# A change to a kernel

A Trainium2 kernel in Tile. Each change is traced through the code before it is run; then its result is given, and at the end why.

## The inputs

From the reference program:

~~~python
D_MODEL = 1024
BATCH = 1
SEQ = 2048
DEPTH = 1
HEAD_DIM = 64
FOX_HEADS = 8
SB_HEADS = 4
POOL_GROUPS = 4
POOL_WINDOWS = (2, 4, 8, 16)
POOL_GROUP_DIM = 64
FOX_W = FOX_HEADS * HEAD_DIM
SB_W = SB_HEADS * HEAD_DIM
POOL_W = POOL_GROUPS * POOL_GROUP_DIM
D_MIX = FOX_W + POOL_W + SB_W
Q_BLOCK = 128
EPS = 1e-6
NEG = -1e30
IN_SPLITS = (
    FOX_W, FOX_W, FOX_W, FOX_W,
    FOX_HEADS,
    POOL_W, POOL_W,
    SB_W, SB_W, SB_W, SB_W,
)
D_IN = sum(IN_SPLITS)
kernel_name = "hybrid_fox_pool_stickbreak_parallel_heads"
_drawn_inputs = setup_inputs
def setup_inputs(seed: int = 0) -> dict:
    key = jax.random.key(seed)
    ks = jax.random.split(key, 10)
    x = jax.random.normal(ks[0], (BATCH, SEQ, D_MODEL), jnp.float32)
    norm_g = 1.0 + 0.02 * jax.random.normal(ks[1], (DEPTH, D_MODEL), jnp.float32)
    w_in = jax.random.normal(ks[2], (DEPTH, D_MODEL, D_IN), jnp.float32) * D_MODEL ** -0.5
    b_f = jax.random.uniform(ks[3], (DEPTH, FOX_HEADS), jnp.float32, 1.0, 4.0)
    q_norm_g = 1.0 + 0.02 * jax.random.normal(ks[4], (DEPTH, HEAD_DIM), jnp.float32)
    k_norm_g = 1.0 + 0.02 * jax.random.normal(ks[5], (DEPTH, HEAD_DIM), jnp.float32)
    w_pool = jax.random.normal(ks[6], (DEPTH, POOL_GROUPS, POOL_GROUP_DIM, POOL_GROUP_DIM), jnp.float32) * POOL_GROUP_DIM ** -0.5
    pool_scale = 1.0 + 0.02 * jax.random.normal(ks[7], (DEPTH, POOL_W), jnp.float32)
    w_out = jax.random.normal(ks[8], (DEPTH, D_MIX, D_MODEL), jnp.float32) * D_MIX ** -0.5
    return {"x": x, "norm_g": norm_g, "w_in": w_in, "b_f": b_f, "q_norm_g": q_norm_g,
            "k_norm_g": k_norm_g, "w_pool": w_pool, "pool_scale": pool_scale, "w_out": w_out}
def setup_inputs(seed=0):
    import zlib
    import numpy as np
    out = dict(_drawn_inputs(seed))
    spreads = {}
    factors = {'norm_g': 5.034, 'q_norm_g': 8.0, 'k_norm_g': 8.0, 'pool_scale': 8.0}
    for name, (base, spread) in spreads.items():
        noise = np.random.default_rng([zlib.crc32(name.encode()), seed]).standard_normal(out[name].shape)
        drawn = base * np.exp(spread * noise) if base else spread * noise
        out[name] = __import__('jax').numpy.asarray(drawn.astype(out[name].dtype))
    for name, factor in factors.items():
        out[name] = (out[name] * factor).astype(out[name].dtype)
    return out
~~~

## The kernel

This version passes the check below. Parts that the changes do not touch are left out, as marked.

~~~python
import math
from contextlib import ExitStack
import concourse.bass as bass
import concourse.tile as tile
from concourse import mybir
from concourse._compat import with_exitstack
from concourse.masks import make_identity
F32 = mybir.dt.float32
F16 = mybir.dt.float16
BF16 = mybir.dt.bfloat16
AF = mybir.ActivationFunctionType
ALU = mybir.AluOpType
AX = mybir.AxisListType
PSUM = bass.MemoryType.PSUM
DRAM = bass.MemoryType.DRAM
P = 128
KT = 8
D = 1024
HD = 64
NH = 4
# ... lines 21 to 23 left out
QS = 4096.0
PS = 16384.0
NEG = -2.0 ** 120
LB = 5
LEAD = 10
DEPTH = 3
TB = 5
PB = 5
# ... lines 32 to 34 left out
SHI = "sv"
SLO = "gg"
SA = "v"
LX = 3
PAT = [9, 9, 10, 10, 11, 11, 12, 12, 13, 13, 14, 14, 15, 15, 15, 15]
XTRA = 32
# ... lines 41 to 46 stand in the diff
QTB = 3
WINDOWS = (2, 4, 8, 16)
@with_exitstack
def hybrid(ctx: ExitStack, tc, xN, w_in, w_out, ng, b_f, qg, kg, w_pool, p_scale, bt_cur, bt_prev, bt_first, out):
    nc = tc.nc
    v, s, g, t, sy = nc.vector, nc.scalar, nc.gpsimd, nc.tensor, nc.sync
    S = xN.shape[0]
    NT = S // P
    CH = min(1024, S)
    const = ctx.enter_context(tc.tile_pool(name="const", bufs=1))
    wpl = ctx.enter_context(tc.tile_pool(name="wpl", bufs=KT))
    big = ctx.enter_context(tc.tile_pool(name="big", bufs=1))
    xp = ctx.enter_context(tc.tile_pool(name="xp", bufs=2))
    at = ctx.enter_context(tc.tile_pool(name="at", bufs=2))
    sm = ctx.enter_context(tc.tile_pool(name="sm", bufs=3))
    pj = ctx.enter_context(tc.tile_pool(name="pj", bufs=3, space=PSUM))
    ps = ctx.enter_context(tc.tile_pool(name="ps", bufs=2, space=PSUM))
    po = ctx.enter_context(tc.tile_pool(name="po", bufs=1, space=PSUM))
    def pick(pattern, k):
        return {"v": v, "g": g, "s": s}[pattern[k % len(pattern)]]
    dr = ctx.enter_context(tc.tile_pool(name="dr", bufs=1, space=DRAM))
    mix = [dr.tile([P, D], F32, name=f"mix{j}", tag=f"mix{j}") for j in range(NT)]
    gat = [dr.tile([P, D], F32, name=f"gat{j}", tag=f"gat{j}") for j in range(NT)]
    xTd = [dr.tile([P, 2, KT, P], F16, name=f"xTd{j}", tag=f"xTd{j}") for j in range(NT)]
    cd = [dr.tile([8, P], F32, name=f"cd{j}", tag=f"cd{j}") for j in range(NT)]
    s.preload_act_table_set("natural_log_exp_and_others")
    ident = const.tile([P, P], F32, name="ident")
    make_identity(nc, ident)
    ones = const.tile([P, P], F32, name="ones")
    g.memset(ones, 1.0)
    tri = const.tile([P, P], F32, name="tri")
    g.affine_select(tri, ones, [[-1, P]], ALU.is_ge, 0.0, base=0, channel_multiplier=1)
    id16 = const.tile([P, P], BF16, name="id16")
    g.tensor_copy(id16, ident)
    zero = at.tile([P, P], BF16, name="zero", tag="oa")
    g.memset(zero, 0.0)
    cmask = const.tile([P, P], BF16, name="cmask")
    g.affine_select(cmask, zero, [[1, P]], ALU.is_ge, NEG, base=0, channel_multiplier=-1)
    ngt = const.tile([P, KT], F32, name="ngt")
# ... lines 86 to 107 stand in the diff
    g.memset(nsum, 0.0)
    def rsqrt(y, a, n, tag):
        l_ = sm.tile([P, n], F32, name=f"l_{tag}", tag=f"rs{n}")
        s.activation(l_, a, AF.Ln)
        s.activation(y, l_, AF.Exp, scale=-0.5)
# ... lines 113 to 117 left out
    class Weights:
        def __init__(self, name, src, c0, widths, gains):
            self.name, self.src, self.c0, self.widths, self.gains = name, src, c0, widths, gains
            self.n = sum(widths)
            self.fa = const.tile([P, KT * len(widths)], F32, name=f"fa{name}")
        def raw(self, kt, a, what):
            c = self.c0 + sum(self.widths[:a])
            wr = xp.tile([P, self.widths[a]], F32, name=f"{what}{self.name}_{kt}_{a}", tag="raw", bufs=LX)
            sy.dma_start(wr, self.src[kt * P:(kt + 1) * P, c:c + self.widths[a]])
            return wr
        def measure(self, kt):
            for a, n in enumerate(self.widths):
                wr = self.raw(kt, a, "wm")
                junk = at.tile([P, n], BF16, name=f"jk{self.name}_{kt}_{a}", tag="pp", bufs=PB)
                acc = self.fa[:, a * KT + kt:a * KT + kt + 1]
                s.activation(junk, wr, AF.Square, scale=ngt[:, kt:kt + 1] if self.gains else 1.0, accum_out=acc)
        def scale(self):
            nm = self.name
            fs = sm.tile([P, 2], F32, name=f"fs{nm}", tag="fs", bufs=1)
            g.memset(fs, 0.0)
            v.tensor_reduce(fs[:, 0:1], self.fa, AX.X, ALU.add)
            pb = pj.tile([P, 512], F32, name=f"pb{nm}", tag="pj")
            t.matmul(pb[:, 0:2], ones, fs, start=True, stop=True)
            sw = const.tile([P, 1], F32, name=f"sw{nm}")
            s.activation(sw, pb[:, 0:1], AF.Ln, bias=tiny[:, 0:1])
            s.activation(sw, sw, AF.Exp, scale=-0.5)
            v.tensor_scalar(sw, sw, WS, None, ALU.mult, ALU.bypass)
            iw = const.tile([P, 1], F32, name=f"iw{nm}")
            v.reciprocal(iw, sw)
            ks = const.tile([P, KT], F32, name=f"ks{nm}")
            if self.gains:
                v.tensor_scalar(iw, iw, 1.0 / HS, None, ALU.mult, ALU.bypass)
                v.tensor_scalar(ks, ngt, sw[:, 0:1], None, ALU.mult, ALU.bypass)
# ... lines 151 to 157 stand in the diff
                for a, n in enumerate(self.widths):
                    wr = self.raw(kt, a, "wr")
                    wt = into(kt, a)
                    sc = self.ks[:, kt:kt + 1]
                    s.activation(wt[:, 0, :], wr, AF.Copy, scale=sc)
# ... lines 163 to 180 stand in the diff
                junk = at.tile([P, n], BF16, name=f"jh_{kt}", tag="pp", bufs=PB)
                if kt % 2:
# ... lines 183 to 188 stand in the diff
    def project(psum, x, w, a, c0, n):
        for kt in range(KT):
            wt = w.w[kt][a]
# ... lines 192 to 203 stand in the diff
        v.tensor_scalar(ssq, ssq, 1.0 / D, EPS, ALU.mult, ALU.add)
        r = sm.tile([P, 1], F32, name=f"r{j}", tag="r")
        rsqrt(r, ssq, 1, f"x{j}")
        v.tensor_scalar(r, r, HS, None, ALU.mult, ALU.bypass)
        return transpose_rows(xn, r, f"x{j}", j)
    def transpose_rows(src, scale, tag, park=None):
# ... lines 210 to 216 stand in the diff
    def load_x(j, ph):
        x = xp.tile([P, 2, KT, P], F16, name=f"xT{ph}{j}", tag="xT", bufs=2)
        s.dma_start(x, xTd[j])
        return x
    def chunks(base):
        c0 = base
        while c0 < S:
            e = min(S, (c0 // CH + 1) * CH)
            yield c0, e
            c0 = e
    def scores(h, qT, Kc, c0, c1_, tag, mask):
        sp = ps.tile([P, 1024], F32, name=f"sp{tag}", tag="sp")
        off = c0 % CH
        b = c0
        while b < c1_:
            e = min(c1_, (b // 512 + 1) * 512)
            m_ = mask and b == c0
            for a in range(2):
                t.matmul(sp[:, b - c0 + off:e - c0 + off], qT[:, a * NH + h, :], Kc[b // 512][:, h, b % 512:b % 512 + e - b], start=(a == 0), stop=(a == 1 and not m_))
            if m_:
                t.matmul(sp[:, off:off + P], id16, cmask, start=False, stop=True)
            b = e
        return sp[:, off:off + c1_ - c0]
    def split_t(p32, n, tag, hi_eng, lo_eng):
        pp = at.tile([P, 2 * CH], F16, name=f"pp{tag}", tag="pp", bufs=PB)
        hi, lo = pp[:, 0:n], pp[:, n:2 * n]
        if hi_eng is s:
            s.copy(hi, p32)
# ... lines 245 to 247 left out
        tt = at.tile([P, 2 * CH // P, P], F16, name=f"tt{tag}", tag="tt", bufs=TB)
        sy.dma_start_transpose(tt[:, :2 * n // P, :], pp[:, :2 * n])
        return tt
    def pv(o, h, parts, Vc):
        first = True
        for n_, (c0, c1_, tt) in enumerate(parts):
            nb = (c1_ - c0) // P
            for b in range(nb):
                jj = c0 // P + b
                vt = Vc[jj // 4][:, jj % 4, h, :]
                last = n_ == len(parts) - 1 and b == nb - 1
                t.matmul(o[:, 0:P], tt[:, b, :], vt, start=first, stop=False)
                t.matmul(o[:, 0:HD], tt[:, nb + b, :], vt[:, 0:HD], start=False, stop=last)
                first = False
    def heads(ap):
        return ap.rearrange("p (h d) -> p h d", h=NH)
    def stacks(tag, j, qsrc, ksrc, sc, Kc):
        qs = at.tile([P, 2, NH, P], F16, name=f"qs{tag}", tag="qs", bufs=QB)
        ks = at.tile([P, NH, P], F16, name=f"ks{tag}", tag="ks")
        qh, ql = qs[:, 0, :, 0:HD], qs[:, 0, :, HD:P]
        pairs16(ks[:, :, 0:HD], ks[:, :, HD:P], heads(ksrc), sc)
        pairs16(qh, ql, heads(qsrc), sc)
        v.tensor_copy(qs[:, 1, :, HD:P], qh)
        v.tensor_copy(qs[:, 1, :, 0:HD], ql)
        qT = at.tile([P, 2 * NH, P], F16, name=f"qT{tag}", tag="qT", bufs=QTB)
        if j % 4 == 3:
            Kc[j // 4] = big.tile([P, NH, 512], F16, name=f"K{tag}", tag="K", bufs=KB)
        o_ = (j % 4) * P
        sy.dma_start_transpose(Kc[j // 4][:, :, o_:o_ + P], ks.rearrange("p h d -> p (h d)"))
        sy.dma_start_transpose(qT, qs.rearrange("p a h d -> p (a h d)"))
        return qT
    def values(ph, i, j, Vc, src):
        if i % 4 == 0:
            Vc[j // 4] = big.tile([P, 4, NH, P], F16, name=f"V{ph}_{i}", tag="V", bufs=VB)
# ... lines 282 to 288 stand in the diff
        def __init__(self, ph, w, cols):
            self.ph, self.w, self.cols = ph, w, cols
            self.first = ph == "a"
# ... lines 292 to 297 stand in the diff
            self.negc = big.tile([P, NH, S], F32, name=f"negc{ph}", tag="aux")
            iw = self.w.iw
            self.i2 = const.tile([P, 1], F32, name=f"i2{ph}")
            v.tensor_scalar(self.i2, iw, iw[:, 0:1], 1.0 / HD, ALU.mult, ALU.mult)
            self.iq = const.tile([P, 1], F32, name=f"iq{ph}")
            v.tensor_scalar(self.iq, iw, QS, None, ALU.mult, ALU.bypass)
            self.iv = const.tile([P, 1], F32, name=f"iv{ph}")
            v.tensor_scalar(self.iv, iw, WS, None, ALU.mult, ALU.bypass)
        def x(self, i):
            j = NT - 1 - i
            return make_x(j) if self.first else load_x(j, self.ph)
        def forget(self, i, j, x, cff):
# ... lines 310 to 315 stand in the diff
            s.activation(e, u, AF.Abs)
            s.activation(e, e, AF.Exp, scale=-1.0)
            w1 = sm.tile([P, 8], F32, name=f"w1{i}", tag="w1")
            v.tensor_scalar(w1, e, 1.0, None, ALU.add, ALU.bypass)
            lw = sm.tile([P, 8], F32, name=f"lw{i}", tag="lw")
            s.activation(lw, w1, AF.Ln)
            v.scalar_tensor_tensor(w1, w1, 1.0, e, ALU.subtract, ALU.subtract)
            v.tensor_tensor(lw, lw, w1, ALU.subtract)
            v.tensor_scalar(u, u, -1.0, 0.0, ALU.mult, ALU.max)
# ... lines 325 to 331 stand in the diff
            v.tensor_tensor(nsum, nsum, nl, ALU.add)
            cn = sm.tile([P, 8], F32, name=f"cn{i}", tag="cn")
            v.tensor_copy(cn, pf[:, 64:72])
            return pf, cn
        def rows(self, i, j, pf, cn):
            t.transpose(pf[0:8, 128:256], cn, ident)
# ... lines 338 to 354 stand in the diff
            v.tensor_reduce(ss, qn.rearrange("p (h d) -> p h d", d=HD), AX.X, ALU.add)
            v.tensor_scalar(ss, ss, self.i2[:, 0:1], EPS, ALU.mult, ALU.add)
            f = sm.tile([P, 8], F32, name=f"f{ph}_{i}", tag="f")
            rsqrt(f, ss, 8, f"qk{ph}_{i}")
            v.tensor_scalar(f, f, self.iq[:, 0:1], None, ALU.mult, ALU.bypass)
# ... lines 360 to 378 stand in the diff
            qT = self.ctx[i]
            cs = list(chunks(j * P))
            n_ = len(cs)
            mm = sm.tile([P, 2], F32, name=f"mm{ph}_{i}_{h}", tag="mm")
            ls = []
            for a, (c0, c1_) in enumerate(cs):
                tag = f"{ph}_{i}_{h}_{a}"
                sp = scores(h, qT, self.Kc, c0, c1_, tag, a == 0)
                lt = at.tile([P, CH], F32, name=f"L{tag}", tag="L", bufs=LB)
                lt = lt[:, :c1_ - c0]
                v.tensor_tensor_reduce(lt, sp, negc[:, h, c0:c1_], c1[:, 0:1], 4 * NEG if a == 0 else mm[:, a - 1:a],
                                       ALU.add, ALU.max, mm[:, a:a + 1])
                ls.append(lt)
            nm = sm.tile([P, 1], F32, name=f"nm{ph}_{i}_{h}", tag="nm")
            v.tensor_scalar(nm, mm[:, n_ - 1:n_], -1.0, math.log(PS), ALU.mult, ALU.add)
            la = sm.tile([P, 2], F32, name=f"la{ph}_{i}_{h}", tag="la")
            parts = []
            for a, (c0, c1_) in enumerate(cs):
                s.activation(ls[a], ls[a], AF.Exp, bias=nm[:, 0:1], accum_out=la[:, a:a + 1])
                tt = split_t(ls[a], c1_ - c0, f"{ph}_{i}_{h}_{a}", pick(FHIA if ph == "a" else FHIB, h + a), pick(FLO, h + a))
                parts.append((c0, c1_, tt))
            if n_ == 2:
                v.tensor_tensor(la[:, 0:1], la[:, 0:1], la[:, 1:2], ALU.add)
            rl = sm.tile([P, 1], F32, name=f"rl{ph}_{i}_{h}", tag="rl", bufs=6)
            v.reciprocal(rl, la[:, 0:1])
            v.tensor_tensor(rl, rl, self.iv, ALU.mult)
            return parts, rl
        def pv(self, i, h, parts, rl):
            j = NT - 1 - i
            if h == 0:
                self.om = at.tile([P, 256], F32, name=f"om{self.ph}_{i}", tag="om")
            self.finish(self.om, h, parts, rl, f"{self.ph}_{i}_{h}")
            if h == NH - 1:
                c = self.col
                s.dma_start(mix[j][:, c:c + 256], self.om)
        def finish(self, om, h, parts, scale, tag):
            o = po.tile([P, 512], F32, name=f"o{tag}", tag="o")
            pv(o, h, parts, self.Vc)
            oa = at.tile([P, HD], F32, name=f"oa{tag}", tag="oa")
            s.activation(oa, o[:, 0:HD], AF.Copy, scale=scale[:, 0:1])
            v.scalar_tensor_tensor(om[:, h * HD:(h + 1) * HD], o[:, HD:P], scale[:, 0:1], oa, ALU.mult, ALU.add)
# ... lines 420 to 426 stand in the diff
            iw = self.w.iw
            self.Kc = {}
            self.c2 = const.tile([P, 1], F32, name="c2")
            v.tensor_scalar(self.c2, iw, iw[:, 0:1], WS * WS / 8.0, ALU.mult, ALU.mult)
            self.nc2 = const.tile([P, 1], F32, name="nc2")
            v.tensor_scalar(self.nc2, self.c2, -1.0, None, ALU.mult, ALU.bypass)
            self.io = const.tile([P, 1], F32, name="io")
            v.tensor_scalar(self.io, iw, WS / PS, None, ALU.mult, ALU.bypass)
        def proj(self, i, x):
# ... lines 436 to 445 stand in the diff
        def qk(self, i, h):
            j = NT - 1 - i
            qT = self.ctx[i]
            parts = []
            rprev = None
            for a, (c0, c1_) in enumerate(chunks(j * P)):
                tag = f"s_{i}_{h}_{a}"
                n = c1_ - c0
                sp = scores(h, qT, self.Kc, c0, c1_, tag, False)
                beta = at.tile([P, CH], F32, name=f"be{tag}", tag="L", bufs=LB)
                s.activation(beta[:, :n], sp, AF.Sigmoid, scale=self.c2[:, 0:1])
                rr = at.tile([P, CH + 1], F32, name=f"rr{tag}", tag="L", bufs=LB)
                gg = rr[:, 1:n + 1]
                s.activation(gg, sp, AF.Sigmoid, scale=self.nc2[:, 0:1])
# ... lines 460 to 462 left out
                if rprev is None:
# ... lines 464 to 468 left out
                v.tensor_tensor_scan(gg, gg, gg, init, ALU.mult, ALU.bypass)
# ... lines 470 to 472 left out
                parts.append((c0, c1_, tt))
            return parts, self.io
    class Pool:
        ph = "p"
# ... lines 477 to 479 left out
        def x(self, i):
            return load_x(NT - 1 - i, "p")
        def start(self):
            iw = self.w.iw
            btc = at.tile([P, 4, P], F32, name="btc", tag="L", bufs=LB)
            btp = at.tile([P, 4, P], F32, name="btp", tag="L", bufs=LB)
            self.btf = at.tile([P, 4, P], F32, name="btf", tag="L", bufs=LB)
            self.b16c = self.aux[:, 8192:8704].rearrange("p (a b) -> p a b", a=4)
            self.b16p = self.aux[:, 8704:9216].rearrange("p (a b) -> p a b", a=4)
            self.wpt = self.aux[:, 9216:9728].bitcast(F32).rearrange("p (a b) -> p a b", a=2)
            self.pst = self.aux[:, 9728:10240].bitcast(F32)
# ... lines 491 to 496 left out
            for k in range(4):
                o_ = (k % 2) * HD
                s.dma_start(self.wpt[o_:o_ + HD, k // 2, o_:o_ + HD], w_pool[k])
            s.dma_start(self.pst, p_scale.partition_broadcast(P))
            v.tensor_scalar(self.pst, self.pst, iw[:, 0:1], WS, ALU.mult, ALU.mult)
        def proj(self, i, x):
            w = self.w
            j = NT - 1 - i
            pp = pj.tile([P, 512], F32, name=f"pp_{i}", tag="pj")
            n = 0
            for _ in project(pp, x, w, 0, 0, 512):
                n += 1
                if i > 0 and n == 3:
                    self.pool(i - 1)
                elif i > 0 and n == 6:
                    self.mixp(i - 1)
                yield
            o_ = 10240 + 512 * (i % 3)
            pxh, pxl = self.aux[:, o_:o_ + 256], self.aux[:, o_ + 256:o_ + 512]
            pairs16(pxh, pxl, pp[:, 0:256], 1.0 / WS)
            pxf = None
            if i == 0:
                pxf = at.tile([P, 256], F32, name="pxf", tag="qn", bufs=QNB)
                s.activation(pxf, pp[:, 0:256], AF.Copy, scale=1.0 / WS)
            keep_gate("p", i, j, pp[:, 256:512], w.iw, 512)
            self.px[i] = (pxh, pxl, pxf)
        def pool(self, i):
            pxh, pxl, pxf = self.px[i]
            pw = pj.tile([P, 512], F32, name=f"pw_{i}", tag="pj")
            for k in range(4):
                o_ = (k % 2) * HD
                dst = pw[o_:o_ + HD, (k // 2) * P:(k // 2) * P + P]
                kc = slice(k * HD, (k + 1) * HD)
                if i == 0:
                    t.matmul(dst, pxf[:, kc], self.btf[:, k, :], start=True, stop=True)
                else:
                    t.matmul(dst, pxh[:, kc], self.b16c[:, k, :], start=True, stop=False)
# ... lines 534 to 540 stand in the diff
            pws = self.pws
            py = pj.tile([P, 512], F32, name=f"py_{i}", tag="pj")
            for k in range(2):
                t.matmul(py[:, k * P:(k + 1) * P], pws[:, k * P:(k + 1) * P], self.wpt[:, k, :], start=True, stop=True)
            ym = at.tile([P, 256], F32, name=f"ym_{i}", tag="om")
            v.tensor_tensor(ym, py[:, 0:256], self.pst, ALU.mult)
            s.dma_start(mix[j][:, 512:768], ym)
    class Out:
        ph = "o"
# ... lines 550 to 554 left out
        def x(self, i):
            j = NT - 1 - i
            mt = xp.tile([P, D], F32, name=f"mt_{i}", tag="raw", bufs=LX)
            s.dma_start(mt, mix[j])
            gt = at.tile([P, D], F32, name=f"go_{i}", tag="L", bufs=LB)
            s.dma_start(gt, gat[j])
            sg = at.tile([P, D], F32, name=f"sg_{i}", tag="L", bufs=LB)
            s.activation(sg, gt, AF.Sigmoid)
            g.tensor_tensor(mt, mt, gt, ALU.mult)
            mx = sm.tile([P, 1], F32, name=f"mx_{i}", tag="mx")
            v.tensor_tensor(mt, mt, sg, ALU.mult)
            v.tensor_reduce(mx, mt, AX.X, ALU.max, apply_absolute_value=True)
            v.tensor_scalar(mx, mx, 1e-30, None, ALU.max, ALU.bypass)
            inv = sm.tile([P, 1], F32, name=f"inv_{i}", tag="inv")
            v.reciprocal(inv, mx)
            v.tensor_scalar(inv, inv, WS, None, ALU.mult, ALU.bypass)
            un = sm.tile([P, 1], F32, name=f"un_{i}", tag="un", bufs=4)
            v.reciprocal(un, inv)
            v.tensor_tensor(un, un, self.w.iw, ALU.mult)
            self.sc[i] = un
            return transpose_rows(mt, inv, f"m{i}")
        def proj(self, i, x):
            j = NT - 1 - i
# ... lines 578 to 586 stand in the diff
                v.scalar_tensor_tensor(xn[:, c], pr, un[:, 0:1], xn[:, c], ALU.mult, ALU.add)
            sy.dma_start(out[j * P:(j + 1) * P, :], xn)
    ws = [Weights("a", w_in, 0, [1024, 8], True), Weights("b", w_in, 1032, [1024], True),
# ... lines 590 to 596 stand in the diff
            phases[3].aux = aux
# ... lines 598 to 604 stand in the diff
    for i in range(NT):
        units.append((2, i))
        units += [(3, p) for p in range(NT) if PAT[p] == i * 16 // NT]
    units += [(4, i) for i in range(NT)]
    at_seg = [0]
    for n, i in units:
        at_seg.append(at_seg[-1] + SEG[n])
    xs = {}
    made = [0]
    def need_x(u):
        while made[0] <= min(u, len(units) - 1):
            n, i = units[made[0]]
            xs[made[0]] = phases[n].x(i)
            made[0] += 1
    def projections():
        for u, (n, i) in enumerate(units):
            need_x(u + 1)
            if i == 0:
                phases[n].start()
            yield from phases[n].proj(i, xs.pop(u))
            if i == NT - 1 and n != 2 and n + 1 < len(phases):
# ... lines 626 to 635 stand in the diff
        while done[0] <= k:
            if next(stream, 0) == 0:
                done[0] = 1 << 30
                return
            done[0] += 1
    pending = []
    def drain(n):
        while len(pending) > n:
            ph_, i_, h_, parts, sc = pending.pop(0)
# ... lines 645 to 654 stand in the diff
        for k, (n, i) in enumerate(plan):
            ph = phases[n]
            base = max(done_at[k], goal[k - 1] if k else done_at[0] + LEAD0)
            advance(base)
            for h in range(NH):
                pending.append((ph, i, h, *ph.qk(i, h)))
                advance(base + (goal[k] - base) * (h + 1) // NH)
                drain(DEPTH)
            ph.ctx.pop(i)
            for m, kt in jobs.get((n, i), ()):
                if kt < KT:
# ... lines 666 to 672 stand in the diff
    cur = np.zeros((P, 4, P), np.float32)
    prev = np.zeros((P, 4, P), np.float32)
    first = np.zeros((P, 4, P), np.float32)
    for k, w in enumerate(WINDOWS):
        for q in range(P):
# ... lines 678 to 682 left out
            for a in range(q, q + n):
                first[a, k, q] = np.float32(1.0) / np.float32(n)
            cur[q, k, q] -= 1.0
            first[q, k, q] -= 1.0
    return cur, prev, first
def _columns():
# ... lines 689 to 693 left out
    a, b = slice(0, 256), slice(256, 512)
    return np.concatenate([fq[a], fk[a], fv[a], fg[a], ff, fq[b], fk[b], fv[b], fg[b], sb, px, pg])
def kernel(**inputs):
    import numpy as np
    import concourse.bacc as bacc
    from concourse.bass_utils import run_bass_kernel_spmd
    a = {k: np.asarray(x) for k, x in inputs.items()}
    S = a["x"].shape[1]
    cur, prev, first = _bands()
    arrays = {
        "xN": a["x"][0, ::-1],
        "w_in": a["w_in"][0][:, _columns()],
        "w_out": a["w_out"][0],
        "ng": a["norm_g"][0].reshape(KT, P).T,
        "b_f": a["b_f"][0],
        "qg": a["q_norm_g"][0],
        "kg": a["k_norm_g"][0],
# ... lines 711 to 714 left out
        "bt_first": first,
# ... lines 716 to 727 left out
~~~

## The check

Each version is built for the chip and then run in the instruction-level simulator with its race detector on. The run must end, and the outputs must be finite and agree with the reference within bounds. A version can fail by a data race, a semaphore race, a deadlock, NaN or inf, wrong values, a read of memory that it has not written, or a refusal by the build. The simulator fills memory that was never written with NaN and refuses most reads of bytes that still belong to an earlier tile. Tile gives a tile its slot at its first write; tiles of one tag take their slots in the order in which the code first writes them, while other ready work may be reordered; a deadlock over slots is found when the kernel is built.

## Change 1, to the kernel above

~~~diff
--- before.py
+++ after.py
@@ -41,6 +41,23 @@
 LEAD0 = 8
 LEADS = {}
 VB = 4
+GB = 2
+XD = 8
+HQ = "yyyyyyyy"
+HF = 3
+IA = (15,)
+IB = (0, 15)
+IS = (0, 15)
+IO = (0,)
+M2 = 1
+M3 = 3
+M4 = 1
+HOOK = 1
+X0 = 2
+X1 = 8
+CU0 = 3
+RO0 = 6
+LT = (10, 10, 10)
 KB = 5
 QB = 1
 QNB = 1
@@ -86,22 +103,6 @@
     s.dma_start(ngt, ng)
     bft = const.tile([P, 8], F32, name="bft")
     s.dma_start(bft, b_f.partition_broadcast(P))
-    qgt = const.tile([P, HD], F32, name="qgt")
-    s.dma_start(qgt, qg.partition_broadcast(P))
-    kgt = const.tile([P, HD], F32, name="kgt")
-    s.dma_start(kgt, kg.partition_broadcast(P))
-    gain = const.tile([P, HD], F32, name="gain")
-    v.tensor_tensor(gain, qgt, kgt, ALU.mult)
-    gmax = const.tile([P, 1], F32, name="gmax")
-    v.tensor_reduce(gmax, gain, AX.X, ALU.max, apply_absolute_value=True)
-    v.tensor_scalar(gmax, gmax, 1e-20, None, ALU.max, ALU.bypass)
-    ginv = const.tile([P, 1], F32, name="ginv")
-    v.reciprocal(ginv, gmax)
-    v.tensor_scalar(gain, gain, ginv[:, 0:1], None, ALU.mult, ALU.bypass)
-    c1 = const.tile([P, 1], F32, name="c1")
-    v.tensor_scalar(c1, gmax, 1.0 / (8.0 * QS * QS), None, ALU.mult, ALU.bypass)
-    c1i = const.tile([P, 1], F32, name="c1i")
-    v.reciprocal(c1i, c1)
     tiny = const.tile([P, 1], F32, name="tiny")
     g.memset(tiny, 1e-30)
     nsum = const.tile([P, 8], F32, name="nsum")
@@ -151,7 +152,7 @@
             else:
                 v.tensor_copy(ks, sw.broadcast_to([P, KT]))
             self.ks, self.iw = ks, iw
-        def load(self, into):
+        def load(self, into, hook=None):
             self.w = []
             for kt in range(KT):
                 row = []
@@ -163,18 +164,23 @@
                     v.scalar_tensor_tensor(wt[:, 1, :], wr, sc, wt[:, 0, :], ALU.mult, ALU.subtract)
                     row.append(wt)
                 self.w.append(row)
+                if hook and kt == HOOK:
+                    hook()
         def slots(self, kt, a):
             if a:
                 return const.tile([P, 2, self.widths[a]], F16, name=f"w{self.name}_{kt}_{a}")
             return wpl.tile([P, 2, self.widths[a]], F16, name=f"w{self.name}_{kt}", tag="w")
-        def hold(self):
-            held = big.tile([P, KT, self.widths[0]], F32, name="held", tag="aux")
-            heldf = at.tile([P, KT, self.widths[1]], F32, name="heldf", tag="qn", bufs=QNB)
+        def fetch(self):
+            self.held = big.tile([P, KT, self.widths[0]], F32, name="held", tag="aux")
+            self.heldf = at.tile([P, KT, self.widths[1]], F32, name="heldf", tag="qn", bufs=QNB)
             n = self.widths[0]
             for kt in range(KT):
                 rows = slice(kt * P, (kt + 1) * P)
-                sy.dma_start(held[:, kt], self.src[rows, self.c0:self.c0 + n])
-            s.dma_start(heldf, self.src[:, self.c0 + n:self.c0 + self.n].rearrange("(k p) c -> p k c", p=P))
+                (s if HQ[kt] == "s" else sy).dma_start(self.held[:, kt], self.src[rows, self.c0:self.c0 + n])
+                if kt == HF:
+                    s.dma_start(self.heldf, self.src[:, self.c0 + n:self.c0 + self.n].rearrange("(k p) c -> p k c", p=P))
+        def hold(self, hooks):
+            held, heldf, n = self.held, self.heldf, self.widths[0]
             g2 = sm.tile([P, KT], F32, name="g2", tag="g2", bufs=1)
             v.tensor_tensor(g2, ngt, ngt, ALU.mult)
             for kt in range(KT):
@@ -183,6 +189,8 @@
                     s.activation(junk, held[:, kt], AF.Square, scale=ngt[:, kt:kt + 1], accum_out=self.fa[:, kt:kt + 1])
                 else:
                     v.tensor_tensor_reduce(junk, held[:, kt], held[:, kt], g2[:, kt:kt + 1], 0.0, ALU.mult, ALU.add, self.fa[:, kt:kt + 1])
+                if kt in hooks:
+                    hooks[kt]()
                 jf = sm.tile([P, 8], F32, name=f"jf_{kt}", tag="jf")
                 v.tensor_tensor_reduce(jf, heldf[:, kt], heldf[:, kt], g2[:, kt:kt + 1], 0.0, ALU.mult, ALU.add, self.fa[:, KT + kt:KT + kt + 1])
             self.raw = lambda kt, a, what: heldf[:, kt] if a else held[:, kt]
@@ -192,12 +200,17 @@
             for i, (xa, wa) in enumerate(((0, 0), (0, 1), (1, 0))):
                 t.matmul(psum, x[:, xa, kt, :], wt[:, wa, c0:c0 + n], start=(kt == 0 and i == 0), stop=(kt == KT - 1 and i == 2))
             yield
+    def together(gens):
+        for kt in range(KT):
+            for gen in gens:
+                next(gen)
+                yield
     def pairs16(hi, lo, src, scale):
         s.activation(hi, src, AF.Copy, scale=scale)
         v.scalar_tensor_tensor(lo, src, scale, hi, ALU.mult, ALU.subtract)
     def make_x(j):
         xn = xp.tile([P, D], F32, name=f"xn{j}", tag="raw", bufs=LX)
-        sy.dma_start(xn, xN[j * P:(j + 1) * P, :])
+        (s if j == NT - 1 else sy).dma_start(xn, xN[j * P:(j + 1) * P, :])
         junk = at.tile([P, D], BF16, name=f"xj{j}", tag="pp", bufs=PB)
         ssq = sm.tile([P, 1], F32, name=f"ssq{j}", tag="ssq")
         s.activation(junk, xn, AF.Square, accum_out=ssq)
@@ -210,7 +223,9 @@
         pp = at.tile([P, 2 * D], F16, name=f"pp{tag}", tag="pp", bufs=PB)
         pairs16(pp[:, 0:D], pp[:, D:2 * D], src, scale[:, 0:1])
         x = xp.tile([P, 2, KT, P], F16, name=f"xT{tag}", tag="xT", bufs=2)
-        sy.dma_start_transpose(x.rearrange("p a k t -> p (a k) t"), pp)
+        tr = sy.dma_start_transpose(x.rearrange("p a k t -> p (a k) t"), pp)
+        if park == NT - 1:
+            tc.keep_in_program_order(tr)
         if park is not None:
             s.dma_start(xTd[park], x)
         return x
@@ -282,7 +297,7 @@
         vt = Vc[j // 4][:, j % 4, :, :]
         pairs16(vt[:, :, 0:HD], vt[:, :, HD:P], heads(src), 1.0 / WS)
     def keep_gate(ph, i, j, src, iw, c):
-        gt = at.tile([P, 256], F32, name=f"gt{ph}_{i}", tag="gt")
+        gt = at.tile([P, 256], F32, name=f"gt{ph}_{i}", tag="gt", bufs=GB)
         s.activation(gt, src, AF.Copy, scale=iw[:, 0:1])
         s.dma_start(gat[j][:, c:c + 256], gt)
     class Fox:
@@ -292,6 +307,7 @@
             self.col = 0 if self.first else 256
             self.Vc = {}
             self.ctx = {}
+            self.late = None
         def start(self):
             ph = self.ph
             self.Kc = {}
@@ -310,6 +326,8 @@
             pf = pj.tile([P, 512], F32, name=f"pf{i}", tag="pj")
             for _ in project(pf[:, 0:8], x, self.w, 1, cff, 8):
                 pass
+            return pf, self.logs(i, pf)
+        def logs(self, i, pf):
             u = sm.tile([P, 8], F32, name=f"u{i}", tag="u")
             v.scalar_tensor_tensor(u, pf[:, 0:8], self.w.iw[:, 0:1], bft, ALU.mult, ALU.add)
             e = sm.tile([P, 8], F32, name=f"e{i}", tag="e")
@@ -325,7 +343,7 @@
             nl = sm.tile([P, 8], F32, name=f"nl{i}", tag="nl")
             v.tensor_tensor(nl, lw, u, ALU.add)
             v.tensor_scalar(nl, nl, c1i[:, 0:1], None, ALU.mult, ALU.bypass)
-            return pf, nl
+            return nl
         def cumulate(self, i, j, pf, nl):
             t.matmul(pf[:, 64:72], tri, nl, start=True, stop=False)
             t.matmul(pf[:, 64:72], ones, nsum, start=False, stop=True)
@@ -338,17 +356,79 @@
             cr = sm.tile([8, P], F32, name=f"cr{i}", tag="cr")
             v.tensor_copy(cr, pf[0:8, 128:256])
             s.dma_start(cd[j], cr)
+        def opening(self, x):
+            w, j = self.w, NT - 1
+            both = ps.tile([P, 1024], F32, name="pqkv0", tag="sp")
+            pf = pj.tile([P, 512], F32, name="pf0", tag="pj")
+            pqk, pvg = both[:, 0:512], both[:, 512:1024]
+            gens = [project(pf[:, 0:8], x, w, 1, 0, 8), project(pqk, x, w, 0, 0, 512), project(pvg, x, w, 0, 512, 512)]
+            for kt in range(KT):
+                for n, gen in enumerate(gens):
+                    next(gen)
+                    if n:
+                        yield
+            nl = self.logs(0, pf)
+            qT = self.normed(0, j, pqk)
+            values(self.ph, 0, j, self.Vc, pvg[:, 0:256])
+            keep_gate(self.ph, 0, j, pvg[:, 256:512], w.iw, 0)
+            self.ctx[0] = qT
+            self.late = (pf, nl)
+        def spread(self, j):
+            h0 = 0 if self.first else NH
+            blk = slice(j * P, (j + 1) * P)
+            s.dma_start(self.negc[:, :, blk], cd[j][h0:h0 + NH, :].partition_broadcast(P))
         def proj(self, i, x):
             ph, w = self.ph, self.w
             j = NT - 1 - i
             cq, cv, cff = self.cols
             h0 = 0 if self.first else NH
+            if self.first and i == 0:
+                yield from self.opening(x)
+                return
             pqk = pj.tile([P, 512], F32, name=f"pqk{ph}_{i}", tag="pj")
             if cff is not None:
                 pf, nl = self.forget(i, j, x, cff)
-            yield from project(pqk, x, w, 0, cq, 512)
+            if i in (IA if self.first else IB):
+                pvg = pj.tile([P, 512], F32, name=f"pvg{ph}_{i}", tag="pj")
+                n = 0
+                for _ in together([project(pqk, x, w, 0, cq, 512), project(pvg, x, w, 0, cv, 512)]):
+                    n += 1
+                    if n == 8 and cff is not None:
+                        pf, cn = self.cumulate(i, j, pf, nl)
+                    elif n == 14 and cff is not None:
+                        self.rows(i, j, pf, cn)
+                    yield
+                self.ctx[i] = self.normed(i, j, pqk)
+                self.spread(j)
+                values(ph, i, j, self.Vc, pvg[:, 0:256])
+                keep_gate(ph, i, j, pvg[:, 256:512], w.iw, h0 * HD)
+                return
+            n = 0
+            for _ in project(pqk, x, w, 0, cq, 512):
+                n += 1
+                if self.late and n == CU0:
+                    pf0, cn0 = self.cumulate(0, NT - 1, *self.late)
+                elif self.late and n == RO0:
+                    self.rows(0, NT - 1, pf0, cn0)
+                    self.spread(NT - 1)
+                    self.late = None
+                yield
             if cff is not None:
                 pf, cn = self.cumulate(i, j, pf, nl)
+            qT = self.normed(i, j, pqk)
+            pvg = pj.tile([P, 512], F32, name=f"pvg{ph}_{i}", tag="pj")
+            n = 0
+            for _ in project(pvg, x, w, 0, cv, 512):
+                n += 1
+                if n == 3 and cff is not None:
+                    self.rows(i, j, pf, cn)
+                yield
+            self.spread(j)
+            values(ph, i, j, self.Vc, pvg[:, 0:256])
+            keep_gate(ph, i, j, pvg[:, 256:512], w.iw, h0 * HD)
+            self.ctx[i] = qT
+        def normed(self, i, j, pqk):
+            ph = self.ph
             qn = at.tile([P, 512], F32, name=f"qn{ph}_{i}", tag="qn", bufs=QNB)
             s.activation(qn, pqk, AF.Square)
             ss = sm.tile([P, 8], F32, name=f"ss{ph}_{i}", tag="ss")
@@ -360,19 +440,7 @@
             v.tensor_tensor(qn.rearrange("p (h d) -> p h d", d=HD), pqk.rearrange("p (h d) -> p h d", d=HD),
                             f.unsqueeze(2).broadcast_to([P, 2 * NH, HD]), ALU.mult)
             g.tensor_tensor(heads(qn[:, 256:512]), heads(qn[:, 256:512]), gain.unsqueeze(1).broadcast_to([P, NH, HD]), ALU.mult)
-            qT = stacks(f"{ph}_{i}", j, qn[:, 0:256], qn[:, 256:512], 1.0, self.Kc)
-            pvg = pj.tile([P, 512], F32, name=f"pvg{ph}_{i}", tag="pj")
-            n = 0
-            for _ in project(pvg, x, w, 0, cv, 512):
-                n += 1
-                if n == 3 and cff is not None:
-                    self.rows(i, j, pf, cn)
-                yield
-            blk = slice(j * P, (j + 1) * P)
-            s.dma_start(self.negc[:, :, blk], cd[j][h0:h0 + NH, :].partition_broadcast(P))
-            values(ph, i, j, self.Vc, pvg[:, 0:256])
-            keep_gate(ph, i, j, pvg[:, 256:512], w.iw, h0 * HD)
-            self.ctx[i] = qT
+            return stacks(f"{ph}_{i}", j, qn[:, 0:256], qn[:, 256:512], 1.0, self.Kc)
         def qk(self, i, h):
             ph, negc = self.ph, self.negc
             j = NT - 1 - i
@@ -420,7 +488,7 @@
     class Stick(Fox):
         def __init__(self, w):
             self.ph, self.w = "s", w
-            self.Vc, self.ctx = {}, {}
+            self.Vc, self.ctx, self.late = {}, {}, None
             self.first = False
             self.col = 768
         def start(self):
@@ -436,10 +504,15 @@
             w = self.w
             j = NT - 1 - i
             pqk = pj.tile([P, 512], F32, name=f"pqks_{i}", tag="pj")
-            yield from project(pqk, x, w, 0, 0, 512)
+            if i in IS:
+                pvg = pj.tile([P, 512], F32, name=f"pvgs_{i}", tag="pj")
+                yield from together([project(pqk, x, w, 0, 0, 512), project(pvg, x, w, 0, 512, 512)])
+            else:
+                yield from project(pqk, x, w, 0, 0, 512)
             qT = stacks(f"s_{i}", j, pqk[:, 0:256], pqk[:, 256:512], 1.0 / WS, self.Kc)
-            pvg = pj.tile([P, 512], F32, name=f"pvgs_{i}", tag="pj")
-            yield from project(pvg, x, w, 0, 512, 512)
+            if i not in IS:
+                pvg = pj.tile([P, 512], F32, name=f"pvgs_{i}", tag="pj")
+                yield from project(pvg, x, w, 0, 512, 512)
             values("s", i, j, self.Vc, pvg[:, 0:256])
             keep_gate("s", i, j, pvg[:, 256:512], w.iw, 768)
             self.ctx[i] = qT
@@ -534,7 +607,7 @@
                     t.matmul(dst, pxl[:, kc], self.b16c[:, k, :], start=False, stop=False)
                     t.matmul(dst, self.px[i - 1][0][:, kc], self.b16p[:, k, :], start=False, stop=False)
                     t.matmul(dst, self.px[i - 1][1][:, kc], self.b16p[:, k, :], start=False, stop=True)
-            self.pws = at.tile([P, 256], F32, name=f"pws_{i}", tag="gt")
+            self.pws = at.tile([P, 256], F32, name=f"pws_{i}", tag="gt", bufs=GB)
             s.copy(self.pws, pw[:, 0:256])
         def mixp(self, i):
             j = NT - 1 - i
@@ -578,9 +651,15 @@
             xn = at.tile([P, D], F32, name=f"xr_{i}", tag="L", bufs=LB)
             s.dma_start(xn, xN[j * P:(j + 1) * P, :])
             un = self.sc.pop(i)
+            if i in IO:
+                prs = [pj.tile([P, 512], F32, name=f"pr_{i}_{k}", tag="pj") for k in range(2)]
+                yield from together([project(prs[k], x, self.w, 0, k * 512, 512) for k in range(2)])
             for k in range(2):
-                pr = pj.tile([P, 512], F32, name=f"pr_{i}_{k}", tag="pj")
-                yield from project(pr, x, self.w, 0, k * 512, 512)
+                if i in IO:
+                    pr = prs[k]
+                else:
+                    pr = pj.tile([P, 512], F32, name=f"pr_{i}_{k}", tag="pj")
+                    yield from project(pr, x, self.w, 0, k * 512, 512)
                 if i == 0:
                     phases[3].pool(NT - 1) if k == 0 else phases[3].mixp(NT - 1)
                 c = slice(k * 512, (k + 1) * 512)
@@ -590,7 +669,7 @@
           Weights("s", w_in, 2056, [1024], True),
           Weights("p", w_in, 3080, [512], True), Weights("o", w_out, 0, [1024], False)]
     phases = [Fox("a", ws[0], (0, 512, 0)), Fox("b", ws[1], (0, 512, None)), Stick(ws[2]), Pool(ws[3]), Out(ws[4])]
-    def load_weights(n):
+    def load_weights(n, hook=None):
         w = ws[n]
         if n == 3:
             aux = big.tile([P, 10240 + 3 * 512], F16, name="auxp", tag="aux")
@@ -598,7 +677,7 @@
             wp = aux[:, 0:8192].rearrange("p (k a n) -> p k a n", k=KT, a=2)
             w.load(lambda kt, a: wp[:, kt])
         else:
-            w.load(w.slots)
+            w.load(w.slots, hook)
     NA = 3
     SEG = (16, 16, 16, 8, 16)
     units = [(n, i) for n in range(2) for i in range(NT)]
@@ -626,10 +705,26 @@
                 load_weights(n + 1)
             if n == 2 and i == 1:
                 load_weights(3)
-    need_x(1)
-    ws[0].hold()
+    ws[0].fetch()
+    ws[0].hold({X0: lambda: need_x(0), X1: lambda: need_x(1)})
     ws[0].scale()
-    load_weights(0)
+    qgt = const.tile([P, HD], F32, name="qgt")
+    s.dma_start(qgt, qg.partition_broadcast(P))
+    kgt = const.tile([P, HD], F32, name="kgt")
+    s.dma_start(kgt, kg.partition_broadcast(P))
+    gain = const.tile([P, HD], F32, name="gain")
+    v.tensor_tensor(gain, qgt, kgt, ALU.mult)
+    gmax = const.tile([P, 1], F32, name="gmax")
+    v.tensor_reduce(gmax, gain, AX.X, ALU.max, apply_absolute_value=True)
+    v.tensor_scalar(gmax, gmax, 1e-20, None, ALU.max, ALU.bypass)
+    ginv = const.tile([P, 1], F32, name="ginv")
+    v.reciprocal(ginv, gmax)
+    v.tensor_scalar(gain, gain, ginv[:, 0:1], None, ALU.mult, ALU.bypass)
+    c1 = const.tile([P, 1], F32, name="c1")
+    v.tensor_scalar(c1, gmax, 1.0 / (8.0 * QS * QS), None, ALU.mult, ALU.bypass)
+    c1i = const.tile([P, 1], F32, name="c1i")
+    v.reciprocal(c1i, c1)
+    load_weights(0, lambda: need_x(1))
     stream = projections()
     done = [0]
     def advance(k):
@@ -645,10 +740,10 @@
             ph_.pv(i_, h_, parts, sc)
     plan = [(n, i) for n in range(NA) for i in range(NT)]
     done_at = [at_seg[units.index(u) + 1] for u in plan]
-    goal = [done_at[min(k + 1, len(plan) - 1)] + LEADS.get(k, LEAD) for k in range(len(plan))]
+    goal = [done_at[min(k + 1, len(plan) - 1)] + LEADS.get(k, LT[k % NT - NT] if k % NT >= NT - len(LT) else LEAD) for k in range(len(plan))]
     goal[-1] = at_seg[units.index((4, 0))] + XTRA
     jobs = {}
-    for m, (n, i0) in enumerate(((0, 3), (1, 1), (1, 5), (2, 1)), 1):
+    for m, (n, i0) in enumerate(((0, 3), (1, M2), (1, M3), (2, M4)), 1):
         for kt in range(KT + 1):
             jobs.setdefault((n, min(NT - 1, i0 + kt + 2 * (kt == KT))), []).append((m, kt))
     with tc.manual_schedule(engines={mybir.EngineType.PE}):
@@ -666,7 +761,9 @@
                     ws[m].measure(kt)
                 else:
                     ws[m].scale()
-        drain(0)
+        while pending:
+            advance(done[0] + XD)
+            drain(len(pending) - 1)
         advance(at_seg[-1])
 def _bands():
     import numpy as np
~~~

### Trace

1. The diff, in order.
 - Constants: `GB`, `XD`, `HQ`, `HF`, `IA`, `IB`, `IS`, `IO`, `M2`-`M4`, `HOOK`, `X0`, `X1`, `CU0`, `RO0`, `LT`.
 - The gain chain (`qgt` to `c1i`) moves from the set-up to after `ws[0].scale()`.
 - `load` takes a hook. `hold` splits into `fetch` and `hold(hooks)`; tags `aux`, `qn`, `pp`.
 - `together` interleaves projections. `make_x` picks a queue. One transpose is kept in program order.
 - `gt` tiles get `bufs=GB`.
 - Fox: `logs`, `opening` (one `sp` tile, one `pj` tile), `spread`, `normed`, and a paired path for `IA`/`IB`.
 - Stick and Out get paired projections for `IS` and `IO`, on tag `pj`.
 - Driver: order of fetch, hold and load; `goal` through `LT`; jobs through `M2`-`M4`; a new final drain.

2. Moved gain chain: is any name read before it is bound? `c1i` is read in `logs`, `gain` in `normed`, `c1` in `qk`. All are called from the stream, which is created after the moved block. `hold` reads `ngt` and `tiny`, which stay early. Closed.

3. Fetch and hooks. `held` and `heldf` are written by DMA in `fetch` before `hold` reads them; `HQ` is all `y`, and at `kt == HF` the `heldf` load goes out. Hook `X0 = 2` calls `need_x(0)`. `X1 = 8` never equals a kt in 0..7, so that entry is dead. `load_weights(0, lambda: need_x(1))` makes x1 at kt 1, and `need_x` counts with `made`, so the later `need_x(u + 1)` does nothing twice. Tag `xT` has 2 slots for x0 and x1. No missing writer here.

4. The opening. `pqk = both[:, 0:512]` and `pvg = both[:, 512:1024]` are 2048 bytes each, one bank apiece; `pf0` has its own `pj` bank. Could one start flag clear another open group's bits? The Trainium skill's PSUM page gives the zero region as one 2 KiB bank per written quadrant, and the three groups are in three banks. The yields are 8 × 2 = 16, matching `SEG[0]`.

5. Late logs of unit 0. In unit 1, `pf1` and `pqk1` are written while `pf0` is alive: three `pj` slots. At n = 3 `self.cumulate(0, NT - 1, *self.late)` runs, at n = 6 `rows` and `spread`. The fourth tile, `pvg1`, is first written after the pqk loop, so `pf0`'s slot is free by then. `nsum` gets unit 0 before `cumulate(1)`. The first `qk` follows `advance(16 + 8)`, which makes 25 calls, so unit 1 is at n = 9, past `spread`. `negc` for block 15 is written by then.

6. Paired path for phase a, unit 15. `forget` writes `pf15` in `pj`. Then `together` writes `pqk15` and `pvg15`, both `pj`. The pool is `bufs=3`, so all three slots are held. Their last uses: `pf15` in `rows` at n == 14; `pqk15` and `pvg15` at kt = 7, followed by `normed`, `values` and `keep_gate`. Question: does any other `pj` tile have its first write between yields of this unit?

7. The other `pj` writer outside the stream is `Weights.scale`: `pb = pj.tile([P, 512], F32, ..., tag="pj")`, then `t.matmul(pb[:, 0:2], ones, fs, start=True, stop=True)`. It is called from the plan loop for kt == KT. For m = 1 the job starts at (0, 3), and the key is `min(15, 3 + 8 + 2) = 13`. So `ws[1].scale()` runs at plan entry (0, 13), after its four heads.

8. Where the stream stands then. `done_at[14]` = at_seg[15] = 15 × 16 = 240. For k = 13, `k % NT = 13 >= NT - 3 = 13`, so `LT[13 - 16]` = `LT[-3]` = 10 and `goal[13]` = 250. The base is max(224, goal[12]) with goal[12] = 224 + 10 = 234. At h = 3 `advance(250)` loops `while done[0] <= k`, leaving done at 251. Units 0 to 14 gave 240 yields, so unit 15 stands at its eleventh. No earlier call overshoots: all targets up to there are at most 250.

9. State at that eleventh yield. n = 11 in `together` is kt 5, first generator. `pqk15` has kt 0..5, `pvg15` has kt 0..4. n == 8 has run `cumulate`, n == 14 has not run `rows`, so `pf15` still has `t.transpose(pf[0:8, 128:256], cn, ident)` to come. All three slots are open, each needing PE instructions that the code issues later. `pb` is a fourth tile.

10. Could the scheduler let the later matmuls pass `pb`? The loop is under `with tc.manual_schedule(engines={mybir.EngineType.PE})`, which names PE as the engine kept in written order. The `pb` matmul therefore stands before the remaining kt 5..7 matmuls and before the transpose. It waits for a `pj` slot; every slot is released only after PE work behind it. This is a cycle over slots. Under the old order the eleventh yield of unit 15 was n = 3 of the `pvg` loop: `pqk` was already consumed, and `rows` had run, so a slot came free without later PE work.

11. Do the other paired units meet the same? In phase b `cff` is None, so unit b15 holds two `pj` tiles and `scale` at (1, 13) for m = 3 takes the third. m = 2 lands on (1, 11), an unpaired unit. Stick's pair also leaves one slot. In Out, `prs` take two, `pool(15)`'s `pw` the third, and `mixp(15)`'s `py` is written after `prs[0]` was consumed and `pw` copied. These do not block.

12. The remaining places: the final loop `advance(done[0] + XD)` then `drain(len(pending) - 1)` empties `pending` one at a time; once the stream ends, `done` becomes 1 << 30 and adding 8 is harmless. `spread` for unit 15 follows `rows` at n = 14. Nothing wrong shows there.

13. Weighing. The data-flow moves close. The slot count at plan entry (0, 13) does not: `pf15`, `pqk15`, `pvg15` and `pb` need four slots of three, in a fixed PE order, on every schedule. The doubt left is how firmly the PE order is held by the builder. The forecast is a deadlock over slots of tag `pj`, found at the build.

Verdict before the run: it deadlocks (chance of passing: 12 in 100).

### Result

The version deadlocked.

~~~text
DeadlockException: Deadlock detected!
Tile fss_9175 (needed by I-9176, InstMemset from kernel.py::138) is waiting for a slot of tag 'fs' of pool 'sm' (bufs=1); all of that tag's slots are held by fsb_5222.
Tile negcb_5433 (needed by I-5793, InstDMACopy from kernel.py::379) is waiting for a slot of tag 'aux' of pool 'big' (bufs=1); all of that tag's slots are held by negca_348.
Tile wrb_3_0_5406 (needed by I-5407, InstDMACopy from kernel.py::127) is waiting for a slot of tag 'raw' of pool 'xp' (bufs=3); all of that tag's slots are held by wrb_0_0_5391, wrb_1_0_5396, wrb_2_0_5401.
Tile xTb14_5431 (needed by I-5432, InstDMACopy from kernel.py::234) is waiting for a slot of tag 'xT' of pool 'xp' (bufs=2); all of that tag's slots are held by xTb15_4976, xTx0_4582.
Tile pbb_5225 (needed by I-5226, InstMatmult from kernel.py::141) is waiting for a slot of tag 'pj' of pool 'pj' (bufs=3); all of that tag's slots are held by pf15_4979, pqka_15_4978, pvga_15_5019.
Tile tta_13_3_1_5166 (needed by I-5167, InstDmaTransposeAnt from kernel.py::264) is waiting for a slot of tag 'tt' of pool 'at' (bufs=5); all of that tag's slots are held by tta_13_1_0_4955, tta_13_1_1_4961, tta_13_2_0_5082, tta_13_2_1_5088, tta_13_3_0_5160.
If the tiles on a line above must be live at the same time, raise bufs= for their tag or give some of them another tag.
  line 821, in kernel: with tile.TileContext(nc) as tc:
~~~

## Trying a fix

Steps 6 to 10 found this fault: `pbb_5225`, written by the `Weights.scale` matmul of `ws[1]` at plan entry (0, 13), waits on `pj` (bufs=3) while `pf15_4979`, `pqka_15_4978` and `pvga_15_5019` hold every slot. Starting that job at 2 puts `scale` at (0, 12), inside unpaired unit 14.

~~~diff
--- before.py
+++ after.py
@@ -744,5 +744,5 @@
     goal[-1] = at_seg[units.index((4, 0))] + XTRA
     jobs = {}
-    for m, (n, i0) in enumerate(((0, 3), (1, M2), (1, M3), (2, M4)), 1):
+    for m, (n, i0) in enumerate(((0, 2), (1, M2), (1, M3), (2, M4)), 1):
         for kt in range(KT + 1):
             jobs.setdefault((n, min(NT - 1, i0 + kt + 2 * (kt == KT))), []).append((m, kt))
~~~

At (0, 12) `goal` is 234, so 235 yields have run and unit 14 stands at its eleventh: `rows` is issued, `pqk` consumed, only `pvg` open, so `pb` finds a slot. All measures end by (0, 9), and `load_weights(1)` still follows. The b pair leaves one slot for the scale at (1, 13). Earlier `raw` loads add modest pressure; the main risk is a second fault in later phases that the deadlock hid. Chance of passing: 83 in 100.

The patched version passed the check.

The run confirms that starting the job at 2 ends the deadlock and that no second fault shows in the check; the patched version was not run on a chip. It cures the fault and keeps the paired unit 15, giving up only one plan entry of distance for this job. "All measures end by (0, 9)" is true of `ws[1]` only: the jobs for m = 2 to 4 measure later. At (1, 13) `pb` still takes the last of three slots.

## Why change 1 failed

A `pj` slot comes free only after the last use of its tile. With PE kept in written order, a matmul that opens a fourth tile must find one of three slots whose remaining uses need no PE instruction behind it. That order is read from `manual_schedule`, and the reported wait fits it. Before the change, yield 11 of unit 15 was `n == 3` of the `pvg` loop, after `rows` and the lines now in `normed`, so only `pvg` still needed later matmuls.

On a chip. The build stops while the instructions are being ordered, so no program exists and nothing reaches a chip.

The trace in hindsight. Steps 7 to 10 decided it, and their numbers hold when recounted. Step 2 is false in "All are called from the stream": `qk` is called in the plan loop, by `ph.qk(i, h)`. Its closing still stands, since that loop also comes after the moved block. Step 2 is also wrong that `hold` reads `tiny`: `scale` reads it, and it is still bound before either is called. In step 5, `n = 9` should be yield 9, which is `n == 1` of the `pvg` loop; that is past `spread` all the same. The result settles the doubt in step 13 about the PE order as far as the reported wait goes. The patched version passed with the pairs of step 11 unchanged, which agrees with that step's finding that they do not block.

To carry over. When projections are interleaved so that several PSUM tiles still need later PE work across yields, be it a matmul or a transpose, count the tag's slots at every yield where other code on the manually ordered PE claims the same tag, such as a weight-scale matmul in a job list.
